# A change to a kernel

A Trainium2 kernel in Tile. Each change is traced through the code before it is run; then its result is given, and at the end why.

## The inputs

From the reference program:

~~~python
D_MODEL = 1024
BATCH = 1
SEQ = 2048
DEPTH = 1
N_MIXERS = 2
N_MEM = 256
MIX_WIDTH = D_MODEL
MEM_HEADS = 4
MEM_WIDTH = MIX_WIDTH // 4
MEM_HEAD_DIM = MEM_WIDTH // MEM_HEADS
MAIN_WIDTH = MIX_WIDTH - MEM_WIDTH
MLA_HEADS = 12
QK_NOPE = 64
QK_ROPE = 32
V_HEAD = MAIN_WIDTH // MLA_HEADS
Q_LORA = (3 * D_MODEL) // 8
KV_LORA = D_MODEL // 4
ROPE_THETA = 10000.0
Q_BLOCK = 128
FNET_GROUPS = 4
FNET_GROUP_DIM = MAIN_WIDTH // FNET_GROUPS
EPS = 1e-6
MLA_IN = Q_LORA + KV_LORA + QK_ROPE + MEM_WIDTH + MIX_WIDTH
FNET_IN = MAIN_WIDTH + MEM_WIDTH + MIX_WIDTH
kernel_name = "hybrid_mla_fnet_memory_encoder"
_drawn_inputs = setup_inputs
def setup_inputs(seed: int = 0) -> dict:
    key = jax.random.key(seed)
    ks = jax.random.split(key, 24)
    f32 = jnp.float32
    def w(k, shape, fan_in):
        return jax.random.normal(k, shape, f32) * (fan_in ** -0.5)
    def gain(k, n):
        return 1.0 + 0.02 * jax.random.normal(k, (n,), f32)
    x = jax.random.normal(ks[0], (BATCH, SEQ, D_MODEL), f32)
    mem = jax.random.normal(ks[1], (BATCH, N_MEM, D_MODEL), f32)
    offsets = jax.random.randint(ks[2], (BATCH, 1), 0, 1024, dtype=jnp.int32)
    positions = (jnp.arange(SEQ, dtype=jnp.int32)[None, :] + offsets).astype(jnp.int32)
    return {
        "x": x,
        "mem": mem,
        "positions": positions,
        "norm_g_l0": gain(ks[3], D_MODEL),
        "w_in_l0": w(ks[4], (D_MODEL, MLA_IN), D_MODEL),
        "q_norm_g_l0": gain(ks[5], Q_LORA),
        "kv_norm_g_l0": gain(ks[6], KV_LORA),
        "w_uq_l0": w(ks[7], (Q_LORA, MLA_HEADS * (QK_NOPE + QK_ROPE)), Q_LORA),
        "w_ukv_l0": w(ks[8], (KV_LORA, MLA_HEADS * (QK_NOPE + V_HEAD)), KV_LORA),
        "mem_norm_g_l0": gain(ks[9], D_MODEL),
        "w_mem_kv_l0": w(ks[10], (D_MODEL, 2 * MEM_WIDTH), D_MODEL),
        "w_out_l0": w(ks[11], (MIX_WIDTH, D_MODEL), MIX_WIDTH),
        "norm_g_l1": gain(ks[12], D_MODEL),
        "w_in_l1": w(ks[13], (D_MODEL, FNET_IN), D_MODEL),
        "w_fnet_l1": w(ks[14], (FNET_GROUPS, FNET_GROUP_DIM, FNET_GROUP_DIM), FNET_GROUP_DIM),
        "mem_norm_g_l1": gain(ks[15], D_MODEL),
        "w_mem_kv_l1": w(ks[16], (D_MODEL, 2 * MEM_WIDTH), D_MODEL),
        "w_out_l1": w(ks[17], (MIX_WIDTH, D_MODEL), MIX_WIDTH),
        "final_norm_g": gain(ks[18], D_MODEL),
    }
def setup_inputs(seed=0):
    import zlib
    import numpy as np
    out = dict(_drawn_inputs(seed))
    spreads = {}
    factors = {'norm_g_l0': 8.0,
     'q_norm_g_l0': 8.0,
     'kv_norm_g_l0': 8.0,
     'mem_norm_g_l0': 8.0,
     'final_norm_g': 2.903}
    for name, (base, spread) in spreads.items():
        noise = np.random.default_rng([zlib.crc32(name.encode()), seed]).standard_normal(out[name].shape)
        drawn = base * np.exp(spread * noise) if base else spread * noise
        out[name] = __import__('jax').numpy.asarray(drawn.astype(out[name].dtype))
    for name, factor in factors.items():
        out[name] = (out[name] * factor).astype(out[name].dtype)
    return out
~~~

## The kernel

This version passes the check below. Parts that the changes do not touch are left out, as marked.

~~~python
from contextlib import ExitStack
import concourse.bass as bass
import concourse.tile as tile
from concourse import mybir
from concourse.masks import make_identity
from concourse._compat import with_exitstack
F16 = mybir.dt.float16
F32 = mybir.dt.float32
BF16 = mybir.dt.bfloat16
I32 = mybir.dt.int32
AF = mybir.ActivationFunctionType
ALU = mybir.AluOpType
AX = mybir.AxisListType
PSUM = bass.MemoryType.PSUM
P = 128
SEQ = 2048
DM = 1024
NT = SEQ // P
NK = DM // P
NMEM = 256
HEADS = 12
NPAIR = HEADS // 2
NOPE = 64
ROPE = 32
QKD = NOPE + ROPE
VD = 64
MHEADS = 4
QL = 384
KVL = 256
QMEM = 256
NW1 = QL + KVL + ROPE + QMEM
NA = QL + ROPE
NB = KVL + QMEM
NPT = NT // 2
GATE = 1024
EPS = 1e-6
CH = 512
NCH = SEQ // CH
TPC = CH // P
WS = 64.0
IWS = 1.0 / WS
XS = 16.0
XW = 1.0 / (XS * WS)
BS = 1.0 / 16.0
DVE_TO = 4
WO_AT = [(40 + (8 + 8 * i) // 16, (8 + 8 * i) % 16, f, i) for i in range(8) for f in (0, 1)]
WO_AT += [(43 + (24 + 6 * i) // 16, (24 + 6 * i) % 16, f, i) for i in range(8) for f in (0, 2)]
LN16 = 2.772588722239781
SC_MLA = 1.0 / float(96.0 ** 0.5)
SC_MEM = 1.0 / 8.0
MROW = 64.0
INV_FREQ = [1.0, 0.5623413324356079, 0.3162277638912201, 0.17782793939113617,
# ... lines 53 to 55 left out
PI = 3.141592653589793
TWO_PI_PARTS = [6.28125, 0.0019354820251464844, -1.7484555314695172e-07]
MAGIC = 12582912.0
@with_exitstack
def kernel_body(ctx: ExitStack, tc: tile.TileContext, a, out: bass.AP):
# ... lines 61 to 65 left out
    sb = ctx.enter_context(tc.tile_pool(name="sb", bufs=1))
    ps = ctx.enter_context(tc.tile_pool(name="ps", bufs=1, space=PSUM))
    pin = [False]
    class Ordered:
        def __init__(self, eng):
            self.eng = eng
        def __getattr__(self, name):
            f = getattr(self.eng, name)
            def g(*args, **kw):
                ins = f(*args, **kw)
                if pin[0]:
                    tc.keep_in_program_order(ins)
                return ins
            return g
    vec, act, gps = Ordered(nc.vector), Ordered(nc.scalar), Ordered(nc.gpsimd)
    dram = ctx.enter_context(tc.tile_pool(name="dram", bufs=1, space=bass.MemoryType.DRAM))
    TAGS = {"B": 29, "V": 4, "W1": 9, "cn": 4, "st": 4, "sm": 2,
            "sc": 3, "m": 3, "pv": 2}
    cnt = [0]
    def T(tag, shape, dt):
        cnt[0] += 1
        return sb.tile(shape, dt, tag=tag, bufs=TAGS[tag], name=f"{tag}_{cnt[0]}")
    def PT(tag):
        cnt[0] += 1
        return ps.tile([P, 512], F32, tag=tag, bufs=TAGS[tag], name=f"ps_{tag}_{cnt[0]}")
    strict = [False]
    def mm(o, lhsT, rhs, start, stop):
        ins = nc.tensor.matmul(o, lhsT, rhs, start=start, stop=stop, skip_group_check=True)
        if strict[0]:
            tc.keep_in_program_order(ins)
        return ins
    def transpose(o, i):
        ins = nc.tensor.transpose(o, i, ident)
        if strict[0]:
            tc.keep_in_program_order(ins)
    def stt(o, i0, s, i1, op0, op1):
        vec.scalar_tensor_tensor(out=o, in0=i0, scalar=s, in1=i1, op0=op0, op1=op1)
    def tsc(o, i, s1, s2, op0, op1):
        vec.tensor_scalar(out=o, in0=i, scalar1=s1, scalar2=s2, op0=op0, op1=op1)
    def acopy(o, i, scale=1.0):
        act.activation(o, i, AF.Copy, scale=scale)
    def evac_hilo(hi, lo, p, scale=1.0):
        acopy(hi, p, scale)
        if scale == 1.0:
            vec.tensor_tensor(lo, p, hi, op=ALU.subtract)
        else:
            stt(lo, p, scale, hi, ALU.mult, ALU.subtract)
    mhalf = sb.tile([P, 2], F32, name="mhalf")
    gps.memset(mhalf, -0.5)
    warm = T("st", [P, 1], F32)
    act.activation(warm, mhalf[:, 0:1], AF.Sin)
    ident = sb.tile([P, P], F32, name="ident")
    make_identity(nc, ident)
    ident16 = sb.tile([P, P], F16, name="ident16")
    vec.tensor_copy(ident16, ident)
    ctab = sb.tile([P, NT, 16], F32, name="ctab")
    stab = sb.tile([P, NT, 16], F32, name="stab")
    cqT = sb.tile([P, 2, 3, SEQ], F16, tag="cq", bufs=1, name="cqT")
    ckvT = sb.tile([P, 2, 2, SEQ], F16, tag="ckv", bufs=1, name="ckvT")
    def load(o, i):
        tc.keep_in_program_order(nc.sync.dma_start(o, i))
    def rsqrt(v, r, t):
        gps.tensor_tensor(r, v, mhalf[:, 0:v.shape[-1]], op=ALU.pow)
        if v.shape[-1] == 1:
            stt(t, v, r, r, ALU.mult, ALU.mult)
        else:
            vec.tensor_tensor(t, r, r, op=ALU.mult)
            vec.tensor_tensor(t, t, v, op=ALU.mult)
        tsc(t, t, -0.5, 1.5, ALU.mult, ALU.add)
        vec.tensor_tensor(r, r, t, op=ALU.mult)
    def rsqrt_on(eng, v, r, t):
        gps.tensor_tensor(r, v, mhalf[:, 0:v.shape[-1]], op=ALU.pow)
        eng.tensor_tensor(t, r, r, op=ALU.mult)
        eng.tensor_tensor(t, t, v, op=ALU.mult)
        eng.tensor_scalar(out=t, in0=t, scalar1=-0.5, scalar2=1.5, op0=ALU.mult, op1=ALU.add)
        eng.tensor_tensor(r, r, t, op=ALU.mult)
    def rms_rows(src, junk, n, scale=1.0):
        st = T("st", [P, 4], F32)
        act.activation(junk, src, AF.Square, scale=scale, accum_out=st[:, 0:1])
        tsc(st[:, 1:2], st[:, 0:1], 1.0 / n, EPS, ALU.mult, ALU.add)
        rsqrt(st[:, 1:2], st[:, 2:3], st[:, 3:4])
        return st[:, 2:3]
    def row_norm(xn):
        hT = T("B", [P, 2, NK, P], F16)
        r = rms_rows(xn, hT[:, 0].rearrange("p k t -> p (k t)").bitcast(BF16), DM)
        vec.tensor_scalar(out=xn, in0=xn, scalar1=r, scalar2=None, op0=ALU.mult)
        return hT
    def row_T(xn, hT, scale=1.0):
        for hf in range(2):
            pt = PT("m")
            for k in range(4):
                kk = hf * 4 + k
                transpose(pt[:, k * P:(k + 1) * P], xn[:, kk * P:(kk + 1) * P])
            p3 = pt.rearrange("p (k t) -> p k t", k=4)
            evac_hilo(hT[:, 0, hf * 4:hf * 4 + 4, :], hT[:, 1, hf * 4:hf * 4 + 4, :], p3, scale)
    def split_w(hi, lo, src, s=WS):
        acopy(hi, src, s)
        stt(lo, src, s, hi, ALU.mult, ALU.subtract)
    def rope(t1, t2, c, s, pa, pb, pc):
        gps.tensor_tensor(pa, t1, c, op=ALU.mult)
        gps.tensor_tensor(pb, t2, s, op=ALU.mult)
        gps.tensor_tensor(pc, t1, s, op=ALU.mult)
        gps.tensor_tensor(t1, pa, pb, op=ALU.subtract)
        gps.tensor_tensor(pa, t2, c, op=ALU.mult)
        gps.tensor_tensor(t2, pa, pc, op=ALU.add)
    gcol = sb.tile([P, 2 * NK], F32, name="gcol")
    nc.sync.dma_start(gcol, a["gcols"])
    junk = sb.tile([P, QL], BF16, name="junk")
    raws = {}
    W1r = {}
    def load_xT(t):
        raws[t] = T("B", [P, DM], F32)
        load(raws[t], a["xT"][t])
    def load_w1(k):
        W1r[k] = T("B", [P, NW1], F32)
        load(W1r[k], a["w1"][k * P:(k + 1) * P, :])
# ... lines 182 to 184 left out
    for k in range(2, NK):
        load_w1(k)
    gc = T("cn", [P, QL + KVL], F32)
    load(gc[:, 0:QL], a["q_norm_g_l0"].partition_broadcast(P))
    load(gc[:, QL:QL + KVL], a["kv_norm_g_l0"].partition_broadcast(P))
    posi = T("cn", [P, 2 * NT], F32)
    load(posi[:, 0:NT].bitcast(I32), a["posT"])
    load(posi[:, NT:NT + 16], a["inv_freq"].partition_broadcast(P))
    vec.tensor_scalar(out=gcol, in0=gcol, scalar1=WS, scalar2=None, op0=ALU.mult)
    rt = sb.tile([P, NT, 3], F32, name="rt")
    def stats(t):
        xs = T("V", [P, DM], F32)
        load(xs, x[t * P:(t + 1) * P, :])
        st = T("st", [P, 4], F32)
        act.activation(xs, xs, AF.Square, accum_out=st[:, 0:1])
        eng = vec if t < DVE_TO else gps
        eng.tensor_scalar(out=st[:, 1:2], in0=st[:, 0:1], scalar1=1.0 / DM, scalar2=EPS, op0=ALU.mult, op1=ALU.add)
        rsqrt_on(eng, st[:, 1:2], st[:, 2:3], st[:, 3:4])
        eng.tensor_scalar(out=rt[:, t, 0:1], in0=st[:, 2:3], scalar1=XW, scalar2=None, op0=ALU.mult)
    def make_tables():
        w = T("cn", [P, 560], F32)
        fr = posi[:, NT:NT + 16]
        posc = w[:, 16:32]
        vec.tensor_copy(posc, posi[:, 0:NT].bitcast(I32))
        angf = w[:, 32:288]
        kf = w[:, 288:544]
        a3 = angf.rearrange("p (t f) -> p t f", t=NT)
        vec.tensor_tensor(a3, posc.unsqueeze(2).to_broadcast([P, NT, 16]),
                                fr.unsqueeze(1).to_broadcast([P, NT, 16]), op=ALU.mult)
        tsc(kf, angf, 1.0 / (2.0 * PI), MAGIC, ALU.mult, ALU.add)
        vec.tensor_scalar(out=kf, in0=kf, scalar1=-MAGIC, scalar2=None, op0=ALU.add)
        for c in TWO_PI_PARTS:
            stt(angf, kf, -c, angf, ALU.mult, ALU.add)
        tsc(angf, angf, PI, -PI, ALU.min, ALU.max)
        act.activation(stab.rearrange("p t f -> p (t f)"), angf, AF.Sin)
        stt(kf, angf, -1.0, angf, ALU.mult, ALU.max)
        tsc(kf, kf, -1.0, PI / 2.0, ALU.mult, ALU.add)
        act.activation(ctab.rearrange("p t f -> p (t f)"), kf, AF.Sin)
    ops = {}
    def hilo(dst, src, eng):
        acopy(dst[0], src)
        eng.tensor_tensor(dst[1], src, dst[0], op=ALU.subtract)
        return dst
    def x_load(i):
        for t in (2 * i, 2 * i + 1):
            raws[t] = T("V", [P, DM], F32)
            load(raws[t], a["xT"][t])
    def x_steps(i):
        o = ops[i] = {}
        H = DM // 2
        def sub(out, i0, i1, op=ALU.subtract):
            gps.tensor_tensor(out, i0, i1, op=op)
        def two(name, src, eng):
            w = T("W1", [P, 2, H], F16)
            o[name] = hilo((w[:, 0], w[:, 1]), src, eng)
        def first():
            for n in range(2):
                xr = raws[2 * i + n]
                acopy(xr, xr, XS)
        hs = []
        def second():
            x0, x1 = raws.pop(2 * i), raws.pop(2 * i + 1)
            w = T("B", [P, 2, DM], F16)
            hilo((w[:, 0], w[:, 1]), x0, vec)
            o["A11"] = (w[:, 0, 0:H], w[:, 1, 0:H])
            o["A12"] = (w[:, 0, H:DM], w[:, 1, H:DM])
            hs.extend((x0[:, 0:H], x0[:, H:DM], x1[:, 0:H], x1[:, H:DM]))
            two("A22", hs[3], vec)
        def third():
            x0a, x0b, x1a, x1b = hs
            sub(x1b, x1a, x1b, ALU.add)
            sub(x1a, x1a, x0a)
            sub(x0a, x0a, x1b)
            two("S2", x0a, vec)
            sub(x0b, x0b, x0a, ALU.add)
            two("S3", x1a, gps)
            two("S1", x1b, gps)
            two("S4", x0b, gps)
        return [first, second, third]
    def prod_mm(ps_, i, an, wn, start, stop, blk, cols=None, js=range(4), fill=None):
        hi, lo = ops[i][an]
        for j in js:
            if fill is not None and j:
                fill()
            js_ = slice(j * P, (j + 1) * P)
            wh, wl = blk(wn, j, 0), blk(wn, j, 1)
            if cols is None:
                o = ps_[:, 0:wh.shape[-1]]
            else:
                o, wh, wl = ps_[:, cols], wh[:, cols], wl[:, cols]
            mm(o, lo[:, js_], wh, start and j == 0, False)
            mm(o, hi[:, js_], wl, False, False)
            ins = mm(o, hi[:, js_], wh, False, stop and j == 3)
        return ins
    W1 = [T("B", [P, 2, NW1], F16) for _ in range(NK)]
    hTs = {}
    A = {}
    def w1_hi(k):
        acopy(W1[k][:, 0], W1r[k], gcol[:, k:k + 1])
    def w1_lo(k):
        stt(W1[k][:, 1], W1r[k], gcol[:, k:k + 1], W1[k][:, 0], ALU.mult, ALU.subtract)
    def x_hi(t):
        if t not in raws:
            load_xT(t)
        hTs[t] = T("B", [P, 2, NK, P], F16)
        ins = nc.scalar.activation(hTs[t][:, 0].rearrange("p k t -> p (k t)"), raws[t], AF.Copy, scale=XS)
        if t > 1:
            tc.keep_in_program_order(ins)
    def x_lo(t):
        h2 = hTs[t].rearrange("p a k t -> p a (k t)")
        stt(h2[:, 1], raws.pop(t), XS, h2[:, 0], ALU.mult, ALU.subtract)
    def split_x(t):
        x_hi(t)
        x_lo(t)
    def mm1a(pp, t, k, which, xl, wl, st, sp):
        w = W1[k][:, wl, 0:NA] if which == 0 else W1[k][:, wl, NA:NW1]
        mm(pp[which][:, 0:w.shape[-1]], hTs[t][:, xl, k, :], w, st, sp)
    def gemm1a(pp, t, which):
        for k in range(NK):
            if k % 2:
                fill1a(which * 4 + k // 2)
            mm1a(pp, t, k, which, 1, 0, k == 0, False)
            mm1a(pp, t, k, which, 0, 1, False, False)
            mm1a(pp, t, k, which, 0, 0, False, k == NK - 1)
    def start1a():
        pps = {}
        def part(t, k, xl, wl):
            for w in range(2):
                mm1a(pps[t], t, k, w, xl, wl, k == 0 and xl == wl == 0, k == NK - 1 and wl == 1)
        for k in range(NK):
            w1_hi(k)
            if k < 2:
                x_hi(k)
                pps[k] = (PT("sc"), PT("pv"))
                x_lo(k)
            w1_lo(k)
            if k == 1:
                part(1, 0, 0, 0)
                part(1, 0, 1, 0)
                part(1, 0, 0, 1)
            for xl, wl in ((0, 0), (1, 0), (0, 1)):
                for t in range(min(k + 1, 2)):
                    part(t, k, xl, wl)
        return pps
    def a_tile(c, j):
        if (c, j) not in A:
            A[(c, j)] = T("B", [P, TPC, 256], F32)
        return A[(c, j)]
    def a_row(t, j):
        return a_tile(t // TPC, j)[:, t % TPC, :]
    def qrow(t):
        return a_row(t, 3)
    rows = {}
    krT = [None]
    def post_a(t, pp):
        pA, pB = pp
        r = rows[t] = T("B", [P, NA + KVL], F32)
        st = T("st", [P, 8], F32)
        act.activation(junk, pA[:, 0:QL], AF.Square, scale=rt[:, t, 0:1], accum_out=st[:, 0:1])
        act.activation(junk[:, 0:KVL], pB[:, 0:KVL], AF.Square, scale=rt[:, t, 0:1], accum_out=st[:, 1:2])
        acopy(qrow(t), pB[:, KVL:NB], rt[:, t, 0:1])
        kr = r[:, QL:NA]
        acopy(kr, pA[:, QL:NA], rt[:, t, 0:1])
        eng = vec if t < DVE_TO else gps
        eng.tensor_scalar(out=st[:, 2:3], in0=st[:, 0:1], scalar1=1.0 / QL, scalar2=EPS, op0=ALU.mult, op1=ALU.add)
        eng.tensor_scalar(out=st[:, 3:4], in0=st[:, 1:2], scalar1=1.0 / KVL, scalar2=EPS, op0=ALU.mult, op1=ALU.add)
        rsqrt_on(eng, st[:, 2:4], st[:, 4:6], st[:, 6:8])
        eng.tensor_scalar(out=st[:, 4:6], in0=st[:, 4:6], scalar1=rt[:, t, 0:1], scalar2=None, op0=ALU.mult)
        stt(r[:, 0:QL], pA[:, 0:QL], st[:, 4:5], gc[:, 0:QL], ALU.mult, ALU.mult)
        stt(r[:, NA:], pB[:, 0:KVL], st[:, 5:6], gc[:, QL:QL + KVL], ALU.mult, ALU.mult)
        sm = T("sm", [P, 3, 16], F32)
        rope(kr[:, 0:16], kr[:, 16:32], ctab[:, t, :], stab[:, t, :], sm[:, 0], sm[:, 1], sm[:, 2])
    def post_b(t):
        cn = rows.pop(t)
        p1 = PT("m")
        for j in range(3):
            transpose(p1[:, j * P:(j + 1) * P], cn[:, j * P:(j + 1) * P])
        p2 = PT("m")
        for j in range(2):
            transpose(p2[:, j * P:(j + 1) * P], cn[:, NA + j * P:NA + (j + 1) * P])
        transpose(p2[0:ROPE, 2 * P:3 * P], cn[:, QL:NA])
        sl = slice(t * P, (t + 1) * P)
        evac_hilo(cqT[:, 0, :, sl], cqT[:, 1, :, sl], p1[:, 0:QL].rearrange("p (j t) -> p j t", j=3))
        evac_hilo(ckvT[:, 0, :, sl], ckvT[:, 1, :, sl], p2[:, 0:KVL].rearrange("p (j t) -> p j t", j=2))
        khi, klo = krT
        evac_hilo(khi[NOPE:QKD, sl], klo[NOPE:QKD, sl], p2[0:ROPE, 2 * P:3 * P])
    kmem = [None]
    vmem = [None]
    wms = {}
    memT = {}
    def load_mem(m):
        memT[m] = T("B", [P, DM], F32)
        load(memT[m], mem[m * P:(m + 1) * P, :])
    def mem_T(m):
        xn, memT[m] = memT[m]
        row_T(xn, memT[m])
    def mem_norm(m):
        xn = memT[m]
        memT[m] = (xn, row_norm(xn))
    def load_wmem(j):
        wf = T("V", [P, 2, 2 * QMEM], F32)
        load(wf, a["w_mem_kv_l0"][j * 256:(j + 1) * 256, :].rearrange("(k p) c -> p k c", p=P))
        wt = wms[j] = T("B", [P, 2, 2, 2 * QMEM], F16)
        for i in range(2):
            kk = NK + j * 2 + i
            split_w(wt[:, i, 0], wt[:, i, 1], wf[:, i, :], gcol[:, kk:kk + 1])
    def wsl(k, h, hl, lo, n):
        return wms[k // 2][:, k % 2, hl, h * QMEM + lo:h * QMEM + lo + n]
    def mem_acc(h, q):
        if h == 0 and q == 0:
            kmem[0] = T("V", [NOPE + 1, 2, 2, 2, NMEM], F16)
            gps.memset(kmem[0][NOPE:NOPE + 1, :, :, 0, :], -MROW)
            vmem[0] = T("cn", [P, 2, MHEADS, 2 * VD + 1], F16)
            gps.memset(vmem[0][:, :, :, 2 * VD:2 * VD + 1], 1.0 / BS)
        if q == 0:
            wms["p"] = (PT("pv"), PT("pv"))
        pp = wms["p"]
        for k in range(q * 4, q * 4 + 4):
            for m in range(2):
                mT = memT[m]
                for i in range(2):
                    if h == 0:
                        o = pp[i][:, m * P:(m + 1) * P]
                        w = lambda hl: wsl(k, 0, hl, i * P, P)
                        terms = ((w(1), mT[:, 0, k, :]), (w(0), mT[:, 1, k, :]), (w(0), mT[:, 0, k, :]))
                        st = k == 0 and m == 0
                    elif i == 0:
                        o = pp[m][:, 0:QMEM]
                        w = lambda hl: wsl(k, 1, hl, 0, QMEM)
                        terms = ((mT[:, 1, k, :], w(0)), (mT[:, 0, k, :], w(1)), (mT[:, 0, k, :], w(0)))
                        st = k == 0
                    else:
                        continue
                    for n, (l, r) in enumerate(terms):
                        mm(o, l, r, st and n == 0, k == NK - 1 and n == 2)
        if q == 1:
            for i in range(2):
                if h == 0:
                    for j in range(2):
                        evac_hilo(kmem[0][0:NOPE, i, j, 0, :], kmem[0][0:NOPE, i, j, 1, :],
                                  pp[i][j * 64:(j + 1) * 64, 0:NMEM], IWS)
                else:
                    p3 = pp[i][:, 0:QMEM].rearrange("p (h d) -> p h d", h=MHEADS)
                    evac_hilo(vmem[0][:, i, :, VD:2 * VD], vmem[0][:, i, :, 0:VD], p3, IWS)
    class Group:
        pass
    def max_steps(g):
# ... lines 432 to 435 left out
        def part(qt, kb):
            def f():
                if g.mcol is None:
                    g.mcol = T("st", [P, TPC, nkb], F32)
                pm = PT("m")
                mm(pm[:, 0:w], g.qhi[0:g.kd, qt * P:(qt + 1) * P], g.khi(kb * w, w), True, True)
                vec.tensor_reduce(g.mcol[:, qt, kb:kb + 1], pm[:, 0:w], axis=AX.X, op=ALU.max)
            return f
        def fin():
            mr = T("st", [P, TPC], F32)
            if nkb > 1:
                vec.tensor_reduce(mr, g.mcol, axis=AX.X, op=ALU.max)
            else:
                vec.tensor_copy(mr, g.mcol.rearrange("p a b -> p (a b)"))
            mh = T("st", [P, TPC], F16)
            tsc(mh, mr, 1.0 / MROW, -LN16 / (g.scale * MROW), ALU.mult, ALU.add)
            pr = PT("m")
            for qt in range(TPC):
                mm(pr[g.dim:g.dim + 1, qt * P:(qt + 1) * P], mh[:, qt:qt + 1], ident16, qt == 0, qt == TPC - 1)
            acopy(g.qhi[g.dim:g.dim + 1, :], pr[g.dim:g.dim + 1, :])
        for qt in range(TPC):
            for kb in range(nkb):
                steps.append(part(qt, kb))
        steps.append(fin)
        return steps
    ucount = [0]
    def scores(g, u):
        s = PT(g.sctag)
        kl = g.klo(u * P, P)
        kh = g.khi(u * P, P)
# ... lines 466 to 470 left out
        if pf is None:
            pf = s
        cast = g.last and u % 2 == 0
        if not cast:
            act.activation(phl[:, 0, :], s, AF.Exp, scale=g.scale)
        act.activation(pf, s, AF.Exp, scale=g.scale)
        if cast:
            vec.tensor_copy(phl[:, 0, :], pf)
        eng = gps if (g.pool_every and ucount[0] % g.pool_every == 0) else vec
        ucount[0] += 1
        eng.tensor_tensor(phl[:, 1, :], pf, phl[:, 0, :], op=ALU.subtract)
        g.p[u] = phl
    def pv(g, u):
        if u == 0:
            g.pv = [PT(g.pvtag), PT(g.pvtag)]
        phl = g.p.pop(u)
        last = u == g.nkeys // P - 1
        vl, vh = g.v(u)
        W = 2 * VD + 1
        for qt in range(TPC):
            o = g.pv[qt // 2]
            b = (qt % 2) * W
            mm(o[:, b:b + W], phl[:, 0, qt * P:(qt + 1) * P], vl, u == 0 and qt % 2 == 0, False)
            mm(o[:, b + VD:b + W], phl[:, 1, qt * P:(qt + 1) * P], vh, False, last)
    def norm_pair(o3):
        sm = T("sm", [P, 2, VD], F32)
        rc = T("st", [P, 2, 1], F32)
        acopy(sm, o3[:, :, 0:VD])
        vec.reciprocal(rc, o3[:, :, 2 * VD:2 * VD + 1])
        vec.tensor_tensor(sm, o3[:, :, VD:2 * VD], sm, op=ALU.add)
        return [(j, sm[:, j, :], rc[:, j, :]) for j in range(2)]
    def evac(g):
        W = 2 * VD + 1
        at = a_tile(g.c, g.col // 256)
        for i in range(2):
            o3 = g.pv[i][:, 0:2 * W].rearrange("p (q w) -> p q w", q=2)
            for j, sm, r in norm_pair(o3):
                gs = at[:, i * 2 + j, g.col % 256:g.col % 256 + VD]
                stt(gs, sm, r, gs, ALU.mult, ALU.mult)
    LAG = 3
    class Stream:
        def __init__(self):
            self.pending = []
        def unit(self, g, u):
            scores(g, u)
            self.pending.append((g, u))
            if len(self.pending) > LAG:
                self.pop()
        def pop(self):
            g, u = self.pending.pop(0)
            pv(g, u)
            if u == g.nkeys // P - 1:
                evac(g)
        def flush(self):
            while self.pending:
                self.pop()
# ... lines 527 to 529 left out
    def mem_steps(t):
        st = {}
        W = 2 * VD + 1
        def qm():
            q = st["q"] = T("W1", [NOPE + 1, MHEADS, 2, P], F16)
            pt = PT("m")
            for i in range(2):
                transpose(pt[:, i * P:(i + 1) * P], qrow(t)[:, i * P:(i + 1) * P])
            for j in range(2):
                evac_hilo(q[0:NOPE, j::2, 0, :], q[0:NOPE, j::2, 1, :],
                          pt[j * 64:(j + 1) * 64, 0:2 * P].rearrange("p (i t) -> p i t", i=2))
        def kt(h, hl, o, n, e=0):
            return kmem[0][0:NOPE + e, h // 2, h % 2, hl, o:o + n]
        def mx():
            mc = T("st", [P, MHEADS], F32)
            for i in range(2):
                pm = PT("m")
                for j in range(2):
                    h = 2 * i + j
                    mm(pm[:, j * NMEM:(j + 1) * NMEM], st["q"][0:NOPE, h, 0, :], kt(h, 0, 0, NMEM), j == 0, True)
                vec.tensor_reduce(mc[:, 2 * i:2 * i + 2], pm.rearrange("p (j k) -> p j k", j=2),
                                        axis=AX.X, op=ALU.max)
            mh = T("st", [P, MHEADS], F16)
            tsc(mh, mc, 1.0 / MROW, -LN16 / (SC_MEM * MROW), ALU.mult, ALU.add)
            st["mh"] = mh
        def fin():
            pr = PT("m")
            for h in range(MHEADS):
                mm(pr[NOPE:NOPE + 1, h * P:(h + 1) * P], st["mh"][:, h:h + 1], ident16, h == 0, h == MHEADS - 1)
            acopy(st["q"][NOPE:NOPE + 1, :, 0, :], pr[NOPE:NOPE + 1, :].rearrange("p (h t) -> p h t", h=MHEADS))
        def sc():
            q = st["q"]
            if not mtile:
                mtile.append(T("V", [P, 2, 2, CH], F16))
# ... lines 564 to 592 left out
    def mla_alloc():
        if not upool:
            upool.extend(T("B", [P, 1024], F32) for _ in range(4))
        tl = upool[uidx[0] % 4]
        uidx[0] += 1
        return tl[:, 0:512].bitcast(F16).rearrange("p (a b) -> p a b", a=2), tl[:, 512:1024]
# ... lines 599 to 602 left out
    Ws = {}
    def load_wp(p):
        su = T("cn", [P, 3, 2 * QKD], F32)
        nc.sync.dma_start(su, a["wuq"][p].rearrange("(k p) c -> p k c", p=P))
        sk = T("cn", [P, 2, 2 * P], F32)
        nc.sync.dma_start(sk, a["wukv"][p].rearrange("(k p) c -> p k c", p=P))
        Ws[p] = (su, sk)
    def prep_w(p):
        if p not in Ws:
            load_wp(p)
        su, sk = Ws.pop(p)
        wu = T("W1", [P, 2, 3, 2 * QKD], F16)
        split_w(wu[:, 0], wu[:, 1], su)
        wk = T("W1", [P, 2, 2, 2 * P], F16)
        split_w(wk[:, 0], wk[:, 1], sk)
        Wp[p] = (wu, wk)
    def alloc_k(p):
        Kt[p] = [[T("B", [P, SEQ], F16) for _ in range(2)] if p or hd else list(krT) for hd in range(2)]
        for hd in range(2):
            gps.memset(Kt[p][hd][0][QKD:QKD + 1, :], -MROW)
        if p:
            copy_kr(p)
    def copy_kr(p):
        for hd in range(2):
            for new, old in zip(Kt[p][hd], krT):
                if new is not old:
                    nc.sync.dma_start(new[NOPE:QKD, :], old[NOPE:QKD, :])
        krT[:] = Kt[p][0]
    def alloc_v(p):
        Vt[p] = [T("V", [P, NT, 2 * VD + 1], F16) for _ in range(2)]
        for hd in range(2):
            gps.memset(Vt[p][hd][:, :, 2 * VD:2 * VD + 1], 1.0 / BS)
    def prep_k(p, c):
        wk = Wp[p][1]
        pk = PT("m")
        sl = slice(c * CH, (c + 1) * CH)
        for k in range(2):
            whi = wk[:, 0, k, 0:P]
            wlo = wk[:, 1, k, 0:P]
            mm(pk, wlo, ckvT[:, 0, k, sl], k == 0, False)
            mm(pk, whi, ckvT[:, 1, k, sl], False, False)
            mm(pk, whi, ckvT[:, 0, k, sl], False, k == 1)
        for hd in range(2):
            hi, lo = Kt[p][hd]
            evac_hilo(hi[0:NOPE, sl], lo[0:NOPE, sl], pk[hd * 64:(hd + 1) * 64, :], IWS)
    def prep_v(p, c):
        wk = Wp[p][1]
        pk = PT("m")
        for i in range(4):
            t = c * 4 + i
            ts_ = slice(t * P, (t + 1) * P)
            for k in range(2):
                vhi = wk[:, 0, k, P:2 * P]
                vlo = wk[:, 1, k, P:2 * P]
                o = pk[:, i * P:(i + 1) * P]
                mm(o, ckvT[:, 1, k, ts_], vhi, k == 0 and i == 0, False)
                mm(o, ckvT[:, 0, k, ts_], vlo, False, False)
                mm(o, ckvT[:, 0, k, ts_], vhi, False, k == 1)
        p4 = pk.rearrange("p (i h d) -> p i h d", i=4, h=2)
        for hd in range(2):
            v = Vt[p][hd]
            evac_hilo(v[:, c * 4:c * 4 + 4, VD:2 * VD], v[:, c * 4:c * 4 + 4, 0:VD], p4[:, :, hd, :], IWS)
    def prep_q_steps(p, c):
        hold = {}
        sl = slice(c * CH, (c + 1) * CH)
        NP = 2 * NOPE
        RP = 2 * ROPE
        def rope_nat():
            wu = Wp[p][0]
            pq = PT("m")
            for i in range(TPC):
                ts_ = slice((c * TPC + i) * P, (c * TPC + i + 1) * P)
                o = pq[:, i * RP:(i + 1) * RP]
                for k in range(3):
                    mm(o, cqT[:, 1, k, ts_], wu[:, 0, k, NP:], k == 0 and i == 0, False)
                    mm(o, cqT[:, 0, k, ts_], wu[:, 1, k, NP:], False, False)
                    mm(o, cqT[:, 0, k, ts_], wu[:, 0, k, NP:], False, k == 2)
            W = TPC * RP
            qn = T("cn", [P, W + 3 * P], F32)
            acopy(qn[:, 0:W], pq[:, 0:W], IWS)
            q4 = qn[:, 0:W].rearrange("p (t h d) -> p t h d", t=TPC, h=2)
            pa, pb, pc = [qn[:, W + n * P:W + (n + 1) * P].rearrange("p (t h f) -> p t h f", t=TPC, h=2)
                          for n in range(3)]
            t0 = c * TPC
            cs = ctab[:, t0:t0 + TPC, :].unsqueeze(2).to_broadcast([P, TPC, 2, 16])
            sn = stab[:, t0:t0 + TPC, :].unsqueeze(2).to_broadcast([P, TPC, 2, 16])
            rope(q4[:, :, :, 0:16], q4[:, :, :, 16:32], cs, sn, pa, pb, pc)
            hold["q"] = qn
        def nope():
            wu = Wp[p][0]
            pq = PT("m")
            for k in range(3):
                mm(pq, wu[:, 1, k, 0:NP], cqT[:, 0, k, sl], k == 0, False)
                mm(pq, wu[:, 0, k, 0:NP], cqT[:, 1, k, sl], False, False)
                mm(pq, wu[:, 0, k, 0:NP], cqT[:, 0, k, sl], False, k == 2)
            for hd in range(2):
                qt = T("W1", [QKD + 1, 2, CH], F16)
                evac_hilo(qt[0:NOPE, 0, :], qt[0:NOPE, 1, :], pq[hd * NOPE:(hd + 1) * NOPE, :], IWS)
                Qt[(p, hd, c)] = qt
        def tr():
            pq = PT("m")
            for i in range(TPC):
                transpose(pq[0:RP, i * P:(i + 1) * P], hold["q"][:, i * RP:(i + 1) * RP])
            for hd in range(2):
                qt = Qt[(p, hd, c)]
                evac_hilo(qt[NOPE:QKD, 0, :], qt[NOPE:QKD, 1, :], pq[hd * ROPE:(hd + 1) * ROPE, :])
        return [rope_nat, nope, tr]
# ... lines 710 to 713 left out
        g.nkeys, g.dim, g.scale = SEQ, QKD, SC_MLA
# ... lines 715 to 727 left out
    fq, hq = [], []
    point = [0]
    def fill():
        point[0] += 1
        if hq and (hq[0][0] <= point[0] or not fq):
            hq.pop(0)[1]()
        elif fq:
            f = fq.pop(0)
            if f is not None:
                f()
    Wg = {}
    wgt, wgr, wgs = {}, {}, {}
    scr = {"b": dram.tile([P, 4, 3, 2, 512], F16, name="scr_b")}
    def wg_load(j):
        r = wgr[j] = [T("B", [P, GATE], F32) for _ in range(2)]
        for b in range(2):
            load(r[b], w_in[(j + 4 * b) * P:(j + 4 * b + 1) * P, NW1:NW1 + GATE])
    def wg_put(name, j, dst, src, eng):
        Wg[(name, j)] = hilo((dst[:, 0], dst[:, 1]), src, eng)
    def wg_base(j, n):
        g = gcol[:, j + 4 * (n > 0):j + 4 * (n > 0) + 1]
        d = T("W1", [P, 2, 512], F16)
        split_w(d[:, 0], d[:, 1], wgr[j][n > 0][:, (n // 2) * 512:(n // 2 + 1) * 512], g)
        nc.sync.dma_start(scr["b"][:, j, n], d)
    def wg_sum(j, n):
# ... lines 753 to 755 left out
        if n == 0:
            gps.tensor_tensor(b11, b12, b11, op=ALU.subtract)
            acopy(b22, b22, gg)
            stt(b12, b12, g, b22, ALU.mult, ALU.subtract)
        elif n == 1:
            stt(b22, b11, g, b22, ALU.mult, ALU.subtract)
            wgt[j] = T("B", [P, 2, 2, 512], F16)
            wg_put("T2", j, wgt[j][:, 0], b22, gps)
        elif n == 2:
            d = wgt[j][:, 1]
            acopy(d[:, 0], b11, g)
            stt(d[:, 1], b11, g, d[:, 0], ALU.mult, ALU.subtract)
            Wg[("T1", j)] = (d[:, 0], d[:, 1])
        elif n == 3:
            wgs[j] = T("B", [P, 2, 2, 512], F16)
            wg_put("T3", j, wgs[j][:, 0], b12, gps)
        else:
            stt(b21, b21, gg, b22, ALU.mult, ALU.add)
            wg_put("T4", j, wgs[j][:, 1], b21, vec)
            wgr.pop(j)
    def wg_reload():
        for j in range(4):
            d = T("B", [P, 2, 2, 512], F16)
            nc.sync.dma_start(d, scr["b"][:, j, 0:2])
            for n, b in enumerate(("B11", "B21")):
                Wg[(b, j)] = (d[:, n, 0], d[:, n, 1])
        for j in range(0, 4, 2):
            d = T("B", [P, 2, 2, 512], F16)
            for n in range(2):
                nc.sync.dma_start(d[:, n], scr["b"][:, j + n, 2])
                Wg[("B22", j + n)] = (d[:, n, 0], d[:, n, 1])
    def wg(name, j, hl):
        return Wg[(name, j)][hl]
    def silu(src, t, h):
        tmp = T("B", [P, 2, 512], F32)
        th, e = tmp[:, 0], tmp[:, 1]
        act.activation(th, src, AF.Tanh, scale=rt[:, t, 1:2])
        act.activation(e, src, AF.Relu, scale=rt[:, t, 2:3])
        act.activation(th, th, AF.Abs)
        act.activation(e, e, AF.Exp, scale=-1.0)
        stt(e, src, rt[:, t, 1:2], e, ALU.mult, ALU.mult)
        for q in range(2):
            qs = slice(q * 256, (q + 1) * 256)
            o = a_row(t, 2 * h + q)
            if 2 * h + q < 3:
                stt(o, th[:, qs], 1.0, e[:, qs], ALU.add, ALU.mult)
            else:
                stt(e[:, qs], th[:, qs], 1.0, e[:, qs], ALU.add, ALU.mult)
                gps.tensor_tensor(o, o, e[:, qs], op=ALU.mult)
    def add(o, i0, i1):
        vec.tensor_tensor(o, i0, i1, op=ALU.add)
    def gate_pair(i, after={}):
        t0, t1 = 2 * i, 2 * i + 1
        X, Y, Z = PT("sc"), PT("sc"), PT("sc")
        num = [0]
        def run(ps_, an, wn, st, sp):
            prod_mm(ps_, i, an, wn, st, sp, wg, fill=fill)
            for f in after.get(num[0], ()):
                f()
            num[0] += 1
        q1, u2, u3 = [T("cn", [P, 512], F32) for _ in range(3)]
        if i:
            run(X, "A11", "B11", True, False)
            acopy(q1, X)
            run(Y, "S2", "T2", True, False)
            add(u2, Y, q1)
# ... lines 822 to 824 left out
            add(u3, u3, Z)
        else:
            run(Y, "S2", "T2", True, False)
            acopy(u2, Y)
            run(Z, "S1", "T1", True, False)
            run(Y, "S3", "T3", False, False)
            acopy(u3, Y)
            add(u3, u3, Z)
            run(X, "A11", "B11", True, False)
            acopy(q1, X)
            add(u3, u3, q1)
            add(u2, u2, q1)
        silu(u3, t1, 1)
        run(X, "A12", "B21", False, True)
        silu(X, t0, 0)
        run(Y, "A22", "T4", False, True)
        add(q1, q1, Y)
        silu(q1, t1, 0)
        run(Z, "S4", "B22", False, True)
        add(u2, u2, Z)
        silu(u2, t0, 1)
    X_AT = (0, 1, 2)
    WG_AT = (1, 2, 3, 5, 7)
    spill = dram.tile([NCH, 3, P, TPC, 256], F32, name="spill")
    def spill_A(c):
        for j in (1, 2, 3):
            nc.sync.dma_start(spill[c, j - 1], A.pop((c, j)))
    def reload_A(j, c):
        nc.sync.dma_start(a_tile(c, j), spill[c, j - 1])
    first = {}
    def first_max():
        first["g"] = mla_group(0, 0, 0)
        fq.extend(max_steps(first["g"]))
    def mem_prep():
        w = [lambda j=j: load_wmem(j) for j in range(4)]
        n = [lambda m=m: mem_norm(m) for m in range(2)]
        tr = [lambda m=m: mem_T(m) for m in range(2)]
        acc = [lambda h=h, q=q: mem_acc(h, q) for h in range(2) for q in range(2)]
        for f in (n[0], w[0], None, n[1], w[1], None, w[2], tr[0], w[3], tr[1], None, *acc):
            fq.extend([f, None])
    mwave = {}
    for t in range(NT):
# ... lines 867 to 870 left out
    def mem_upto(t):
        while mwave and (mwave[0] is None or mwave[0][0] <= t):
            w = mwave.pop(0)
            if w is None:
                if t == NT - 1:
                    fq.append(None)
                continue
            u, n = w
            fq.append(lambda u=u, n=n: mst.setdefault(u, mem_steps(u) if u not in mst else None)[n]())
    pps = start1a()
    load_xT(2)
# ... lines 882 to 884 left out
    stats(0)
    stats(1)
    load_xT(4)
    wq = []
    for j in range(4):
        wq.append(lambda j=j: wg_load(j))
        wq.extend([lambda j=j, n=n: wg_base(j, n) for n in range(3)])
        wq.extend([lambda j=j, n=n: wg_sum(j, n) for n in range(5)])
    side = {}
    def fill1a(p):
        point[0] += 1
        for f in side.pop(p, ()):
            f()
        if p in (0, 1, 2, 3, 5, 6, 7) and fq and side["t"] > 2:
            f = fq.pop(0)
            if f is not None:
                f()
        if p in WG_AT and wq and side["t"] > 4:
            wq.pop(0)()
    mem_prep()
    for t in range(NT):
        strict[0] = t > 1
        pp = pps.get(t)
        if pp is None:
            side = {"t": t}
            add_ = lambda p, f: side.setdefault(p, []).append(f)
            if t > 2:
                add_(4, lambda: post_b(t - 1))
            if t == 3:
                add_(0, lambda: post_b(0))
                add_(2, lambda: post_b(1))
            if t + 2 < NT:
                add_(1, lambda: x_hi(t + 2))
                add_(2, lambda: x_lo(t + 2))
                add_(6, lambda: stats(t + 2))
            if 4 < t + 4 < NT:
                add_(3, lambda: load_xT(t + 4))
            if t == 2:
                add_(4, lambda: load_mem(0))
                add_(5, lambda: load_mem(1))
            if t == NT - 2:
                add_(3, lambda: x_load(0))
            if t == NT - 1:
                for p, f in zip((2, 5, 7), x_steps(0)):
                    add_(p, f)
            pp = (PT("sc"), PT("sc"))
            for w in range(2):
                gemm1a(pp, t, w)
        else:
            if t == 0:
                split_x(t + 3)
            else:
                load_xT(5)
            stats(t + 2)
        post_a(t, pp)
        if t > 1:
            mem_upto(t - 1)
    hq.clear()
    hq.append((point[0] + 4, lambda: post_b(NT - 1)))
    mem_upto(NT - 1)
    wg_reload()
    for i, c in ((1, 0.5), (2, -1.0)):
        vec.tensor_scalar(out=rt[:, :, i:i + 1], in0=rt[:, :, 0:1], scalar1=c, scalar2=None, op0=ALU.mult)
    x_load(1)
    for i in range(NPT):
        if i == NPT - 3:
            fq.extend([lambda: load_wp(0), None, None, lambda: prep_w(0)])
        if i == NPT - 2:
            fq.extend([None, lambda: (alloc_k(0), copy_kr(0))])
            for c in range(NCH):
                fq.extend([lambda c=c: prep_k(0, c), None])
            fq.append(lambda: alloc_v(0))
            for c in range(NCH):
                fq.extend([None, lambda c=c: prep_v(0, c)])
        if i == NPT - 1:
            fq.extend(prep_q_steps(0, 0))
            fq.append(first_max)
        hooks = {}
        if i + 1 < NPT:
            for n, f in zip(X_AT, x_steps(i + 1)):
                hooks.setdefault(n, []).append(f)
        if i + 2 < NPT:
            hooks.setdefault(X_AT[2], []).append(lambda: x_load(i + 2))
        gate_pair(i, hooks)
        if i % 2:
            spill_A(i // 2)
    while hq or fq:
        fill()
    mtag[0] = "m"
    strict[0] = False
    order = [(p, hd, c) for p in range(NPAIR) for c in range(NCH) for hd in range(2)]
    cur = first["g"]
    wot = []
    wob = {}
    wo_in = a["w_out_l0"]
    raw = {}
    def load_wo(i):
        j, n = i // 2, i % 2
        r = []
        for b in range(2):
            t = T("cn", [P, 2, 256], F32)
            rows = wo_in[(j + 4 * b) * P:(j + 4 * b + 1) * P, :].rearrange("p (b c) -> p b c", b=2)
            nc.sync.dma_start(t, rows[:, :, n * 256:(n + 1) * 256])
            r.append(t)
        raw[i] = r
    def wo_hilo(hi, lo, src, eng):
        if eng is nc.scalar:
            tc.keep_in_program_order(act.activation(hi, src, AF.Copy, scale=WS))
            acopy(src, src, WS)
            gps.tensor_tensor(lo, src, hi, op=ALU.subtract)
            return
        else:
            tc.keep_in_program_order(eng.tensor_scalar(out=hi, in0=src, scalar1=WS, scalar2=None, op0=ALU.mult))
        stt(lo, src, WS, hi, ALU.mult, ALU.subtract)
    def wo_diff(i):
        j, n = i // 2, i % 2
        r1, r2 = raw.pop(i)
        if not wot:
            wot.extend(T("B", [P, 2, 2, 512], F16) for _ in range(4))
            wob["t"] = sb.tile([P, 4, 2, 2, 512], F16, tag="ckv", bufs=1, name="wob_t")
        sub = lambda o, x0, x1: gps.tensor_tensor(o, x0, x1, op=ALU.subtract)
# ... lines 1006 to 1012 left out
    def wo_base(i):
        j, n = i // 2, i % 2
        r1, r2 = raw.pop(i)
        if "b" not in wob:
            wob["b"] = sb.tile([P, 4, 2, 3, 512], F16, tag="cq", bufs=1, name="wob_b")
        w = wob["b"]
        nsl = slice(n * 256, (n + 1) * 256)
        wo_hilo(w[:, j, 0, 0, nsl], w[:, j, 1, 0, nsl], r1[:, 0], gps)
        wo_hilo(w[:, j, 0, 1:3, nsl], w[:, j, 1, 1:3, nsl], r2, gps)
    def wo(name, k, hl):
        if name in ("T1", "T3"):
            return wot[k][:, hl, ("T1", "T3").index(name), :]
        if name in ("T4", "T2"):
            return wob["t"][:, k, hl, ("T4", "T2").index(name), :]
        return wob["b"][:, k, hl, ("B11", "B21", "B22").index(name), :]
    for gi, (p, hd, c) in enumerate(order):
        slots = [[] for _ in range(16)]
        j = gi % 8
        if hd == 0:
            np_, nc_ = (p, c + 1) if c < NCH - 1 else (p + 1, 0)
            if p == NPAIR - 1 and c:
                np_, nc_ = p, c + 2
        if hd == 0 or gi == len(order) - 7:
            if hd:
                np_, nc_ = p, 2
            if np_ < NPAIR and nc_ < NCH:
                st = prep_q_steps(np_, nc_)
                for u, s in zip((3, 6, 11), st):
                    slots[u].append(s)
        if p + 1 < NPAIR:
            if j == 0:
                slots[8].append(lambda p=p: prep_w(p + 1))
                slots[12].append(lambda p=p: (alloc_k(p + 1), alloc_v(p + 1)))
            if j in (1, 3):
                for n, u in ((0, 3), (1, 11)):
                    slots[u].append(lambda p=p, cc=(j // 2) * 2 + n: prep_k(p + 1, cc))
            if j in (5, 7):
                for n, u in ((0, 3), (1, 11)):
                    slots[u].append(lambda p=p, cc=((j - 4) // 2) * 2 + n: prep_v(p + 1, cc))
        for g, u, f, i in WO_AT:
            if g == gi:
                slots[u].append(lambda f=f, i=i: (load_wo, wo_diff, wo_base)[f](i))
        if 2 <= gi < 14:
            slots[0].append(lambda n=gi - 2: reload_A(1 + n // NCH, n % NCH))
        if gi + 1 < len(order):
            hold = {}
            def mk(n, key):
                def f():
                    if "g" not in hold:
                        hold["g"] = mla_group(*key)
                        hold["s"] = max_steps(hold["g"])
                    hold["s"][n]()
                return f
            for n in range(16):
                slots[(n * 13) // 16 if True else n].append(mk(n, order[gi + 1]))
            slots[14].append(mk(16, order[gi + 1]))
        for u in range(16):
            stream.unit(cur, u)
# ... lines 1071 to 1077 left out
    SC = IWS / BS
    def branch_T(i):
        o = {}
        g1, g2 = 2 * i, 2 * i + 1
        def tr(t, h):
            pt = PT("m")
            for k in range(4):
                transpose(pt[:, k * P:(k + 1) * P], a_row(t, 2 * h + k // 2)[:, (k % 2) * P:(k % 2 + 1) * P])
            return pt
        def put(name, p, dst, eng):
            o[name] = hilo((dst[:, 0:4 * P], dst[:, 4 * P:8 * P]), p, eng)
        def comb(x0, x1, op, out=None):
            t = out if out is not None else T("cn", [P, 512], F32)
            vec.tensor_tensor(t, x0, x1, op=op)
            return t
# ... lines 1093 to 1097 left out
        s3 = T("cn", [P, 512], F32)
        acopy(s3, a21)
        s1 = comb(s3, a22, ALU.add)
        s2 = comb(s1, a11, ALU.subtract)
        put("S2", s2, T("W1", [P, 8 * P], F16), gps)
        comb(a11, s3, ALU.subtract, s3)
        put("S3", s3, T("W1", [P, 8 * P], F16), gps)
        put("S1", s1, T("W1", [P, 8 * P], F16), gps)
        put("A22", a22, T("W1", [P, 8 * P], F16), vec)
        ops[i] = o
        def rest():
            a12 = tr(g1, 1)
            put("A12", a12, half[:, 1], vec)
            s4 = comb(a12, s2, ALU.subtract)
            put("S4", s4, T("W1", [P, 8 * P], F16), gps)
        return rest
    chain = [None]
    def prod(ps_, i, an, wn, start, stop, cols=None):
        args = (ps_, i, an, wn, start, stop, wo, cols)
        if chain[0] is None or start:
            chain[0] = prod_mm(*args)
        else:
            with tc.issue_after(chain[0].ins):
                chain[0] = prod_mm(*args)
    gf = T("V", [P, DM], F32)
    nc.scalar.dma_start(gf, a["final_norm_g"].partition_broadcast(P))
    L, R = slice(0, 512), slice(512, DM)
    def finish(t, y, junk):
        r = rms_rows(y, junk, DM)
        stt(y, y, r, gf, ALU.mult, ALU.mult)
        nc.sync.dma_start(outf[t * P:(t + 1) * P, :], y)
    branch_T(0)()
    for i in range(NT // 2):
# ... lines 1131 to 1138 left out
        X, Y, Z = PT("pv" if i else "sc"), PT("sc"), PT("sc")
        prod(X, i, "A11", "B11", True, False)
        acopy(p1, X, SC)
        gps.tensor_tensor(y1[:, L], y1[:, L], p1, op=ALU.add)
        prod(Y, i, "S2", "T2", True, False)
# ... lines 1144 to 1167 left out
    sq = T("st", [P, 8], F32)
    def square(y, junk, cs, n):
        act.activation(junk[:, cs], y[:, cs], AF.Square, accum_out=sq[:, n:n + 1])
    def rstd(n0, n1):
        st = T("st", [P, 4], F32)
        vec.tensor_reduce(st[:, 0:1], sq[:, n0:n1], axis=AX.X, op=ALU.add)
        tsc(st[:, 1:2], st[:, 0:1], 1.0 / DM, EPS, ALU.mult, ALU.add)
        rsqrt(st[:, 1:2], st[:, 2:3], st[:, 3:4])
        return st[:, 2:3]
# ... lines 1177 to 1184 left out
    for n in range(2):
        cs = slice(n * 256, (n + 1) * 256)
        ys = slice(512 + n * 256, 512 + (n + 1) * 256)
        Z = PT("pv" if n else "sc")
# ... lines 1189 to 1193 left out
    vec.tensor_scalar(out=yg[:, L], in0=yg[:, L], scalar1=r0, scalar2=None, op0=ALU.mult)
# ... lines 1195 to 1197 left out
_INS = ["x", "mem", "w_in_l0", "q_norm_g_l0", "kv_norm_g_l0", "w_mem_kv_l0", "w_out_l0", "final_norm_g"]
def kernel(**inputs):
# ... lines 1200 to 1205 left out
    def put(name, a):
        a = _np.ascontiguousarray(a)
        arrays[f"in_{name}_dram"] = a
        aps[name] = nc.dram_tensor(f"in_{name}_dram", a.shape, mybir.dt.from_np(a.dtype),
                                   kind="ExternalInput").ap()
# ... lines 1211 to 1226 left out
    out = nc.dram_tensor("out_0_dram", (1, SEQ, DM), F32, kind="ExternalOutput").ap()
# ... lines 1228 to 1232 left out
~~~

## The check

Each version is built for the chip and then run in the instruction-level simulator with its race detector on. The run must end, and the outputs must be finite and agree with the reference within bounds. A version can fail by a data race, a semaphore race, a deadlock, NaN or inf, wrong values, a read of memory that it has not written, or a refusal by the build. The simulator fills memory that was never written with NaN and refuses most reads of bytes that still belong to an earlier tile. Tile gives a tile its slot at its first write; tiles of one tag take their slots in the order in which the code first writes them, while other ready work may be reordered; a deadlock over slots is found when the kernel is built.

## Change 1, to the kernel above

~~~diff
--- before.py
+++ after.py
@@ -235,7 +235,7 @@
         def sub(out, i0, i1, op=ALU.subtract):
             gps.tensor_tensor(out, i0, i1, op=op)
         def two(name, src, eng):
-            w = T("W1", [P, 2, H], F16)
+            w = T("V" if i == NPT - 1 and name in ("A22", "S4") else "W1", [P, 2, H], F16)
             o[name] = hilo((w[:, 0], w[:, 1]), src, eng)
         def first():
             for n in range(2):
@@ -336,24 +336,26 @@
         return a_row(t, 3)
     rows = {}
     krT = [None]
-    def post_a(t, pp):
-        pA, pB = pp
+    def post_norm(t, p, n, o, g):
+        eng = vec if t < DVE_TO else gps
+        st = T("st", [P, 4], F32)
+        act.activation(junk[:, 0:n], p, AF.Square, scale=rt[:, t, 0:1], accum_out=st[:, 0:1])
+        eng.tensor_scalar(out=st[:, 1:2], in0=st[:, 0:1], scalar1=1.0 / n, scalar2=EPS, op0=ALU.mult, op1=ALU.add)
+        rsqrt_on(eng, st[:, 1:2], st[:, 2:3], st[:, 3:4])
+        eng.tensor_scalar(out=st[:, 2:3], in0=st[:, 2:3], scalar1=rt[:, t, 0:1], scalar2=None, op0=ALU.mult)
+        return lambda: stt(o, p, st[:, 2:3], g, ALU.mult, ALU.mult)
+    def post_a0(t, pA):
         r = rows[t] = T("B", [P, NA + KVL], F32)
-        st = T("st", [P, 8], F32)
-        act.activation(junk, pA[:, 0:QL], AF.Square, scale=rt[:, t, 0:1], accum_out=st[:, 0:1])
-        act.activation(junk[:, 0:KVL], pB[:, 0:KVL], AF.Square, scale=rt[:, t, 0:1], accum_out=st[:, 1:2])
-        acopy(qrow(t), pB[:, KVL:NB], rt[:, t, 0:1])
         kr = r[:, QL:NA]
+        f = post_norm(t, pA[:, 0:QL], QL, r[:, 0:QL], gc[:, 0:QL])
         acopy(kr, pA[:, QL:NA], rt[:, t, 0:1])
-        eng = vec if t < DVE_TO else gps
-        eng.tensor_scalar(out=st[:, 2:3], in0=st[:, 0:1], scalar1=1.0 / QL, scalar2=EPS, op0=ALU.mult, op1=ALU.add)
-        eng.tensor_scalar(out=st[:, 3:4], in0=st[:, 1:2], scalar1=1.0 / KVL, scalar2=EPS, op0=ALU.mult, op1=ALU.add)
-        rsqrt_on(eng, st[:, 2:4], st[:, 4:6], st[:, 6:8])
-        eng.tensor_scalar(out=st[:, 4:6], in0=st[:, 4:6], scalar1=rt[:, t, 0:1], scalar2=None, op0=ALU.mult)
-        stt(r[:, 0:QL], pA[:, 0:QL], st[:, 4:5], gc[:, 0:QL], ALU.mult, ALU.mult)
-        stt(r[:, NA:], pB[:, 0:KVL], st[:, 5:6], gc[:, QL:QL + KVL], ALU.mult, ALU.mult)
+        f()
         sm = T("sm", [P, 3, 16], F32)
         rope(kr[:, 0:16], kr[:, 16:32], ctab[:, t, :], stab[:, t, :], sm[:, 0], sm[:, 1], sm[:, 2])
+    def post_a1(t, pB):
+        f = post_norm(t, pB[:, 0:KVL], KVL, rows[t][:, NA:], gc[:, QL:QL + KVL])
+        acopy(qrow(t), pB[:, KVL:NB], rt[:, t, 0:1])
+        f()
     def post_b(t):
         cn = rows.pop(t)
         p1 = PT("m")
@@ -927,37 +929,43 @@
             if t == NT - 1:
                 for p, f in zip((2, 5, 7), x_steps(0)):
                     add_(p, f)
-            pp = (PT("sc"), PT("sc"))
-            for w in range(2):
-                gemm1a(pp, t, w)
+            pp = [PT("sc"), None]
+            gemm1a(pp, t, 0)
+            post_a0(t, pp[0])
+            pp[1] = PT("sc")
+            gemm1a(pp, t, 1)
+            post_a1(t, pp[1])
         else:
             if t == 0:
                 split_x(t + 3)
             else:
                 load_xT(5)
             stats(t + 2)
-        post_a(t, pp)
+            post_a0(t, pp[0])
+            post_a1(t, pp[1])
         if t > 1:
             mem_upto(t - 1)
     hq.clear()
     hq.append((point[0] + 4, lambda: post_b(NT - 1)))
     mem_upto(NT - 1)
+    fq[:] = [f for g in fq for f in (g, None)]
     wg_reload()
     for i, c in ((1, 0.5), (2, -1.0)):
         vec.tensor_scalar(out=rt[:, :, i:i + 1], in0=rt[:, :, 0:1], scalar1=c, scalar2=None, op0=ALU.mult)
     x_load(1)
     for i in range(NPT):
         if i == NPT - 3:
-            fq.extend([lambda: load_wp(0), None, None, lambda: prep_w(0)])
-        if i == NPT - 2:
-            fq.extend([None, lambda: (alloc_k(0), copy_kr(0))])
+            fq.extend([lambda: load_wp(0), *[None] * 6, lambda: prep_w(0), *[None] * 3])
+            fq.extend([lambda: (alloc_k(0), copy_kr(0)), None])
             for c in range(NCH):
                 fq.extend([lambda c=c: prep_k(0, c), None])
-            fq.append(lambda: alloc_v(0))
+        if i == NPT - 2:
+            fq.extend([lambda: alloc_v(0), None])
             for c in range(NCH):
-                fq.extend([None, lambda c=c: prep_v(0, c)])
+                fq.extend([lambda c=c: prep_v(0, c), None])
+            for f in prep_q_steps(0, 0):
+                fq.extend([f, None, None])
         if i == NPT - 1:
-            fq.extend(prep_q_steps(0, 0))
             fq.append(first_max)
         hooks = {}
         if i + 1 < NPT:
~~~

### Trace

1. The diff, in order.
- `two` takes tag "V" instead of "W1" for A22 and S4 of i = 7 (NPT = 8). The tile is [128, 2, 512] F16, 2 KiB.
- `post_a` becomes `post_norm`, `post_a0` and `post_a1`, with separate "st" tiles [128, 4]. `rows[t]` ("B") is allocated in `post_a0`.
- The phase-1 loop calls `post_a0` between the two `gemm1a` halves, and the second "sc" bank is requested later.
- `fq` is rewritten with a None after each entry.
- Pair 0's preparation moves: loading, `prep_w`, `alloc_k` and `prep_k` at i = 5; `alloc_v`, `prep_v` and `prep_q_steps` at i = 6; `first_max` stays at i = 7.

2. Are the operands of `post_norm` legal? The Square reads PSUM on `act` into `junk[:, 0:n]`. The small columns are SBUF on `vec` or `gps`. The final `stt` reads PSUM once, on `vec`. GpSimd gets no PSUM operand, as the Trainium skill requires. Columns 0 to 3 are each written before they are read: accum, mean, power, temporary. Values match the old code: 1/n with n = 384 or 256, then a multiply by `rt`.

3. Does any name fail? `rows[t]` is set in `post_a0` before `post_a1` reads it. For t = 0 and 1 both calls run after both banks are complete. For t >= 2, `gemm1a(pp, t, 0)` indexes only `pp[0]`, and `pp[1]` is assigned before half 1. The lambda `post_b(t - 1)` at p = 4 runs inside the same trip and pops row t-1, while row t stays. Banks: "sc" has three slots and two are used per trip. Tile orders each evacuation against the matmuls, so no bank is shared unordered.

4. Does the earlier row in "B" hang? At t = 3, `post_b(0)` at p = 0 and `post_b(1)` at p = 2 precede `post_a0(3)`, and `post_b(2)` follows at p = 4. That is one extra B tile for half a trip. At t = 15 the visible live set is 8 (W1) + 4 (A column 3) + 1 or 2 (hTs) + 2 rows + 8 (wgt, wgs) + 1 (x_steps), about 25 of 29. Nothing printed shows a cycle here.

5. Fill points per gate. `prod_mm` calls `fill` at j = 1, 2, 3, three per product. `gate_pair` has seven products, so 21 fills. Hooks after products 0, 1 and 2 fall after fills 3, 6 and 9. The queue at i = 5 receives 1 + 6 + 1 + 3 + 2 + 8 = 21 entries, exactly one gate. At i = 6 it receives 2 + 8 + 9 = 19.

6. Does "W1" (9 slots) hold? In gate 5 `prep_w` lands on fill 8: after S2(5) has been used, the set is at most A22, S4, S3, S1 of 5, then A22(6), wu and wk, and products release more before `third`. In gate 6, at `nope`, wu (1; wk is free after `prep_v(0, 3)`), A22 and S4 of 6 (2), S2, S3 and S1 of 7 (3), and the two Q tiles give 8. It fits, which accounts for moving A22 and S4 of i = 7 elsewhere.

7. Does "V" (4 slots) hold in gate 6? `x_load(7)` runs as a hook of gate 5 and writes `raws[14]` and `raws[15]`: two slots. kmem and mtile hold the other two until the memory work ends. Then `alloc_v(0)` first-writes two V tiles through `gps.memset(Vt[p][hd][:, :, 2 * VD:2 * VD + 1], 1.0 / BS)`; these live until pair 0's attention. Then `two("A22", hs[3], vec)` asks for V, in `second`, after fill 6; S4 asks in `third`, after fill 9.

8. Which comes first, `alloc_v` or A22? With no backlog entering gate 5, its 21 entries are consumed in its 21 fills, so `alloc_v` is fill 1 of gate 6. Order on V: raws 14, raws 15, Vt0, Vt1, A22, S4. After Vt1 all four slots are taken. A22 waits for a slot. The raws cannot release: A22's own `acopy(dst[0], src)` reads `hs[3]`, the second half of `raws[15]`, and `third` reads both tiles afterwards. Vt is released only after pair 0's attention, which follows the gates. A22 therefore waits on itself.

9. Could a backlog put `alloc_v` later? If `alloc_v` came after `third`, A22 and S4 would take kmem's and mtile's slots and Vt would take those of the raws, without a cycle. That needs at least nine entries left when gate 5 starts. If it fell between fills 6 and 9, raws 2 + A22 + Vt0 fill the tag and Vt1 waits on raws whose release needs S4, behind Vt1.

10. Size of the backlog. `mem_prep` queues 15 × 2 = 30 entries. `fill1a` pops up to 7 a trip for t = 3 to 15, 91 in all. Each of 16 tiles adds its `mem_steps`; four or more functions are visible (qm, mx, fin, sc) and the rest, with the `mwave` lines, are left out. At 5 a tile, 30 + 80 - 91 = 19 remain plus some Nones; at 6, about 35. Doubled, that is roughly 40 to 80 against 5 × 21 - 1 = 104 fills in gates 0 to 4, so the queue empties. About 57 or more left before doubling would be needed for a saving backlog, near 7 or 8 steps a tile.

11. In the old order `alloc_v` met at worst raws 2 + Vt 2 = 4, since A22 was in W1; the tag switch creates the excess.

12. Remaining data checks. `prep_v` reads `Wp[0]` and `ckvT`, complete once `post_b(15)` ran from `hq` early in gate 0. `prep_q_steps(0, 0)` follows `prep_w`. `first_max` reads Qt and Kt, both queued earlier. No unwritten read appears.

13. Weighing. Arithmetic, operands and PSUM order close. The one fault is the V-tag cycle of step 8, found at build if the queue is empty when gate 5 begins, which the visible counts favour; the unseen step count leaves room for a pass. The forecast is a deadlock over V slots.

Verdict before the run: it deadlocks (chance of passing: 36 in 100).

### Result

The version deadlocked.

~~~text
DeadlockException: Deadlock detected!
Tile V_666_4875 (needed by I-4876, InstActivation from kernel.py::75) is waiting for a slot of tag 'V' of pool 'sb' (bufs=4); all of that tag's slots are held by V_643_4634, V_644_4636, V_661_4786, V_662_4787.
If the tiles on a line above must be live at the same time, raise bufs= for their tag or give some of them another tag.
  line 1236, in kernel: with _tile.TileContext(nc, schedule_with_timeline_sim=True) as tc:
~~~

## Trying a fix

Step 8 found this cycle. V_643_4634 and V_644_4636 are raws 14 and 15, V_661_4786 and V_662_4787 are the tiles of `alloc_v(0)`, and V_666_4875 is A22 of i = 7. The fix puts `alloc_v(0)` after `third`, hence at fill 10 or later.

~~~diff
--- before.py
+++ after.py
@@ -961,9 +961,9 @@
                 fq.extend([lambda c=c: prep_k(0, c), None])
         if i == NPT - 2:
+            for f in prep_q_steps(0, 0):
+                fq.extend([f, None, None])
             fq.extend([lambda: alloc_v(0), None])
             for c in range(NCH):
                 fq.extend([lambda c=c: prep_v(0, c), None])
-            for f in prep_q_steps(0, 0):
-                fq.extend([f, None, None])
         if i == NPT - 1:
             fq.append(first_max)
~~~

Nine query entries now precede `alloc_v(0)`, so it comes at fill 10 at the earliest, after A22 and S4 have joined the raws in V; the Vt tiles then take the raws' slots. The new risk is W1: `nope` at fill 4 brings it to exactly nine, and S1 of i = 7 then waits for product 3 of gate 6, which likely needs nothing later. A pass is favoured. Chance of passing: 82 in 100.

The patched version passed the check.

The run confirms that the cycle is gone and that nine "W1" slots suffice with `nope` at fill 4; the patched version was not run on a chip. The patch cures the fault and keeps the change's moves, giving up the early place of `prep_v` in gate 6. By the printed lines `alloc_v(0)` at fills 7 to 9, after `second` alone, would move the wait from A22 to S4, which could then take A22's slot after A22's product in gate 7. The W1 forecast guesses at left-out product lines.

## Why change 1 failed

The deciding rule is the check's: a tile takes its slot at its first write, in code order within a tag. Neither raw can free before A22 is written, and the Vt tiles live past the gates, so the tag never opens. Before the change A22 and S4 were in "W1", so the raws and Vt filled the four "V" slots without a waiter in front of the raws' last readers.

On a chip. The build stops while the instructions are being ordered, so no program exists and nothing reaches a chip.

The trace in hindsight. Step 8 decided it, with the right four holders and the right waiter. The last sentence of step 9 is false: "Vt1 waits on raws whose release needs S4". Only `raws[14]` needs S4; `raws[15]` is free after S3 and S1, both in "W1", so Vt1 can take its slot. At S4 there is no cycle either: S4 then finds `raws[14]`, A22, Vt0 and Vt1 in the four slots, and the last readers of `raws[14]` are the instructions that write S4, but A22's slot frees after its own product in gate 7, which comes before S4's. Step 10 rested on left-out `mem_steps` and `mwave` lines. The first result settles it: between 644 and 661 lie 16 names, which equals 2 from `alloc_k(0)`, 4 from `prep_k`, 4 from `silu` and 6 at the start of gate 6. The three names between 662 and 666 fit two calls of `prep_v` and the "B" tile of `second`, so `alloc_v(0)` ran at fill 1 or 2. So the queue had likely been empty when gate 5 began, or held one entry at most; one would leave the same names and move each fill by one. The patched version stays clear of the cycle in both cases.

To carry over. When a tile is moved to another tag and an allocation on that tag is moved earlier, list the tag's first writes in code order and ask, for each holder separately, whether its last reader is the waiting tile's own write or stands behind it. When one waiter is served, ask the same for the next first write on the tag.
